# A change to a kernel

A Trainium2 kernel in raw Bass. Each change is traced through the code before it is run; then its result is given, and at the end why.

## The inputs

From the reference program:

~~~python
D_MODEL = 1024
BATCH = 1
SEQ = 512
DEPTH = 2
HEAD_DIM = 64
A_HEADS = 4
A_PATTERNS = ((128, 1), (512, 4), (2048, 16))
B_HEADS = 4
B_Q_RANK = 384
B_KV_RANK = 256
B_NOPE = 64
B_ROPE = 32
B_V = 64
C_Q_HEADS = 8
C_KV_HEADS = 2
GRID_W = 64
ROPE_THETA = 10000.0
REL_BUCKETS = 32
REL_MAX_DIST = 1024
D_FF = 4 * D_MODEL
Q_BLOCK = 128
EPS = 1e-6
NEG_BIG = -1e30
ALPHA = (2 * DEPTH) ** 0.25
BETA = (8 * DEPTH) ** -0.25
ADA_INIT = 0.1
A_W = A_HEADS * HEAD_DIM
IN_SIZES = (A_W, A_W, A_W,
            B_Q_RANK, B_KV_RANK, B_ROPE,
            C_Q_HEADS * HEAD_DIM, C_KV_HEADS * HEAD_DIM, C_KV_HEADS * HEAD_DIM)
IN_COLS = sum(IN_SIZES)
IN_SPLITS = tuple(int(v) for v in np.cumsum(IN_SIZES)[:-1])
MIX_OUT = A_W + B_HEADS * B_V + C_Q_HEADS * HEAD_DIM
kernel_name = 'hybrid_dilated_mla_axialgqa_encoder'
_drawn_inputs = setup_inputs
def setup_inputs(seed: int = 0) -> dict:
    key = jax.random.key(seed)
    ks = jax.random.split(key, 20)
    f32 = jnp.float32
    nrm = lambda k, shape, s: jax.random.normal(k, shape, f32) * s
    gain = lambda k, shape: 1.0 + 0.01 * jax.random.normal(k, shape, f32)
    return {
        'x': nrm(ks[0], (BATCH, SEQ, D_MODEL), 1.0),
        'c': nrm(ks[1], (BATCH, D_MODEL), 1.0),
        'w_ada': nrm(ks[2], (DEPTH, D_MODEL, 6 * D_MODEL), ADA_INIT * D_MODEL ** -0.5),
        'b_ada': nrm(ks[3], (DEPTH, 6 * D_MODEL), 0.01),
        'w_in': nrm(ks[4], (DEPTH, D_MODEL, IN_COLS), D_MODEL ** -0.5),
        'mla_q_norm': gain(ks[5], (DEPTH, B_Q_RANK)),
        'mla_w_uq': nrm(ks[6], (DEPTH, B_Q_RANK, B_HEADS * (B_NOPE + B_ROPE)), B_Q_RANK ** -0.5),
        'mla_kv_norm': gain(ks[7], (DEPTH, B_KV_RANK)),
        'mla_w_ukv': nrm(ks[8], (DEPTH, B_KV_RANK, B_HEADS * (B_NOPE + B_V)), B_KV_RANK ** -0.5),
        'gqa_q_norm': gain(ks[9], (DEPTH, HEAD_DIM)),
        'gqa_k_norm': gain(ks[10], (DEPTH, HEAD_DIM)),
        'rel_bias': nrm(ks[11], (REL_BUCKETS, A_HEADS), 0.5),
        'w_o': nrm(ks[12], (DEPTH, MIX_OUT, D_MODEL), BETA * MIX_OUT ** -0.5),
        'ln1_g': gain(ks[13], (DEPTH, D_MODEL)),
        'ln1_b': nrm(ks[14], (DEPTH, D_MODEL), 0.01),
        'w1': nrm(ks[15], (DEPTH, D_MODEL, D_FF), D_MODEL ** -0.5),
        'w2': nrm(ks[16], (DEPTH, D_FF, D_MODEL), BETA * D_FF ** -0.5),
        'ln2_g': gain(ks[17], (DEPTH, D_MODEL)),
        'ln2_b': nrm(ks[18], (DEPTH, D_MODEL), 0.01),
    }
def setup_inputs(seed=0):
    import zlib
    import numpy as np
    out = dict(_drawn_inputs(seed))
    spreads = {}
    factors = {'b_ada': 4.586,
     'mla_q_norm': 8.0,
     'mla_w_uq': 2.759,
     'mla_kv_norm': 8.0,
     'gqa_q_norm': 8.0,
     'gqa_k_norm': 8.0,
     'rel_bias': 3.589,
     'ln1_g': 3.778,
     'ln1_b': 3.781,
     'ln2_g': 3.9,
     'ln2_b': 3.82}
    for name, (base, spread) in spreads.items():
        noise = np.random.default_rng([zlib.crc32(name.encode()), seed]).standard_normal(out[name].shape)
        drawn = base * np.exp(spread * noise) if base else spread * noise
        out[name] = __import__('jax').numpy.asarray(drawn.astype(out[name].dtype))
    for name, factor in factors.items():
        out[name] = (out[name] * factor).astype(out[name].dtype)
    return out
~~~

## The kernel

This version passes the check below. Parts that the changes do not touch are left out, as marked.

~~~python
import concourse.bass as bass
from concourse import mybir
from contextlib import ExitStack
import numpy as np
D = 1024
S = 512
DEPTH = 2
P = 128
KT = D // P
TT = S // P
HD = 64
FF = 4 * D
GROUPS = FF // 512
RQ, RKV, NOPE, ROPE = 384, 256, 64, 32
ALPHA = (2 * DEPTH) ** 0.25
EPS = 1e-6
SC_A = HD ** -0.5
SC_B = (NOPE + ROPE) ** -0.5
RING = 8
CHUNKS = [("w_in", 1440, 384), ("w_in", 1824, 384), ("w_in", 768, 384), ("w_in", 1152, 288),
          ("w_in", 512, 256), ("w_in", 0, 512), ("w_o", 0, 512), ("w_o", 512, 512)]
C_QA, C_QKV, B_CQ, B_CKV, A_V, A_QK, WO0, WO1 = range(8)
WO_ORDER = [4, 5, 6, 7, 0, 1, 2, 3]
PRE = 8 * len(CHUNKS)
SLABS = PRE + 16 * GROUPS
NBLK = 12
AHEAD = 4
OWN = NBLK - AHEAD
ADA_LOADS = {7: [0], 8: [1], 13: [2], 17: [3], 24: [4], 26: [5], 38: [6], 42: [7], 47: [8], 49: [9], 52: [10],
             55: [11, 12, 13], 58: [14], 60: [15]}
JOBS = [("ln0", 4, 0), ("ln1", 4, 0), ("cqa", 4, 0), ("cqkv", 4, 0), ("bcq", 4, 0), ("bckv", 4, 0),
        ("tc", 4, 0), ("tk", 1, 3), ("av", 4, 0), ("tkv", 1, 2), ("ad0", 2, 0), ("aqk", 4, 0),
        ("uq", 2, 2), ("uk", 2, 0), ("bv", 4, 0), ("ad1", 2, 0), ("ad2", 2, 0),
        ("wo0", 0, 4), ("wo1", 0, 4), ("ad3", 2, 0), ("ln2", 4, 0), ("ln3", 4, 0), ("w1", 4, 0)]
JOB = {name: i for i, (name, _, _) in enumerate(JOBS)}
READY = {"ln0": 4, "ln1": 4, "tc": 4, "tk": 4, "tkv": 3, "uq": 4, "uk": 2, "bv": 4, "ln2": 4, "ln3": 4}
A_PRE = sum(a for _, a, _ in JOBS)
D_PRE = sum(d for _, _, d in JOBS)
A_LAYER = A_PRE + 4 * (GROUPS - 1) + AHEAD
D_LAYER = D_PRE + 8 * GROUPS
B_LAYER = sum(READY.values())
HEADS = [("C", h) for h in range(8)] + [("A", h) for h in range(4)] + [("B", h) for h in range(4)]
NH = len(HEADS)
KV = [i // 4 if i < 8 else i - 6 for i in range(NH)]
NKV = KV[-1] + 1
UNITS = NH * TT
T_LAG, LO_LAG, PV_LAG = 3, 4, 6
ATT_STEPS = UNITS + PV_LAG + 1
OUT_AT = [(4 + h // 2, h % 2) if m == "C" else (h // 2, h % 2) if m == "A" else (2 + h // 2, h % 2)
          for m, h in HEADS]
def a_before(name):
    return sum(a for _, a, _ in JOBS[:JOB[name]])
def d_before(name):
    return sum(d for _, _, d in JOBS[:JOB[name]])
def ready_before(name):
    return sum(READY.get(n, 0) for n, _, _ in JOBS[:JOB[name]])
def trunk(nc, t_in, out, scratch):
    F32, F32R = mybir.dt.float32, mybir.dt.float32r
    ALU, ACT, AX = mybir.AluOpType, mybir.ActivationFunctionType, mybir.AxisListType
    with ExitStack() as ctx:
        usable = nc.sbuf_usable_end - nc.sbuf_base - 1024
        arena = ctx.enter_context(nc.sbuf_tensor("arena", [P, usable // 4], F32))
        base = -(-nc.sbuf_base // 64) * 64 + 0
        start = nc.sbuf_usable_end - usable
        start = 1216
        cursor = [start]
        def keep(name, shape, dt=F32):
            n = int(np.prod(shape[1:])) * 4
            n = -(-n // 32) * 32
            t = nc.alloc_sbuf_tensor_at(name, list(shape), dt, offset=cursor[0])
            cursor[0] += n
            return t
        X = keep("X", [P, TT, D])
        hT_hi = keep("hT_hi", [P, KT, S], F32R)
# ... lines 75 to 101 left out
        u0 = cursor[0]
        def over(name, shape, at, dt=F32):
            n = int(np.prod(shape[1:])) * 4
            assert u0 + at + n <= nc.sbuf_usable_end, (name, u0 + at + n, nc.sbuf_usable_end)
            return nc.alloc_sbuf_tensor_at(name, list(shape), dt, offset=u0 + at)
        qkA = over("qkA", [P, 4, S], 0)
        qC = over("qC", [P, 4, S], 8192)
        kC = over("kC", [P, S], 16384)
        qB = over("qB", [P, 4, S], 18432)
        kB = over("kB", [P, 4, S], 26624)
        vA = over("vA", [P, TT, 256], 34816)
        vB = over("vB", [P, TT, 256], 38912)
        vC = over("vC", [P, TT, 128], 43008)
        q_hi = over("q_hi", [P, 2, S], 45056, F32R)
        q_lo = over("q_lo", [P, 2, S], 49152, F32R)
        k_hi = over("k_hi", [P, 2, S], 53248, F32R)
        k_lo = over("k_lo", [P, 2, S], 57344, F32R)
        v_hi = over("v_hi", [P, 2, TT, HD], 61440, F32R)
        v_lo = over("v_lo", [P, 2, TT, HD], 63488, F32R)
# ... lines 121 to 150 left out
        bank = [ctx.enter_context(nc.psum_tensor(f"bank{i}", [P, 512], F32)) for i in range(8)]
        def banks(job):
            return bank[4:] if job % 2 else bank[:4]
        def t_bank(u):
            return bank[(3, 4, 7)[u % 3]]
        def sem(name):
            return ctx.enter_context(nc.semaphore(name))
# ... lines 158 to 170 left out
        csq_done, cms_done, crstd_done, c_roped = map(sem, ("csq_done", "cms_done", "crstd_done", "c_roped"))
        bms_done, brstd_done, kr_roped = sem("bms_done"), sem("brstd_done"), sem("kr_roped")
        tile_done = sem("tile_done")
        x_gated = sem("x_gated")
        out_ready = sem("out_ready")
        cq_scaled, ckv_scaled = sem("cq_scaled"), sem("ckv_scaled")
        ropec_in = sem("ropec_in")
        bT_hi_done = sem("bT_hi_done")
        head_hi, head_ready, v_hi_done, v_ready = map(sem, ("head_hi", "head_ready", "v_hi_done", "v_ready"))
        scored, maxed, exped, summed, normed, transposed, pt_hi_done, pt_ready, pv_done, y_hi_done, y_ready = map(
            sem, ("scored", "maxed", "exped", "summed", "normed", "transposed", "pt_hi_done", "pt_ready",
                  "pv_done", "y_hi_done", "y_ready"))
        relu_done, h2_ready, acc_zero = sem("relu_done"), sem("h2_ready"), sem("acc_zero")
        var_ready, rstd_ready, shift_ready = sem("var_ready"), sem("rstd_ready"), sem("shift_ready")
        dve_step, pool_step = sem("dve_step"), sem("pool_step")
        passed = sem("passed")
        f32 = lambda ap: ap.bitcast(F32)
        def wait_apart(engine, semaphore, value):
            engine.wait_ge(semaphore, value)
            engine.sem_inc(passed, 1)
        MV_MEAN, MV_VAR, MV_VE, MV_RSTD, MV_SHIFT = range(5)
        block = ctx.enter_context(nc.Block())
        @block.sync
        def _(sp):
            sp.dma_start(c_col[:, 0, :], t_in["c_col"]).then_inc(c_in, 16)
            sp.dma_start(rel[:, :], t_in["rel_bias"]).then_inc(rel_in, 16)
            def ada_load(lay, col, half):
                src = t_in["w_ada"][lay, 512 * half:512 * half + 512, col].rearrange("(k p) n -> p k n", p=P)
                sp.dma_start(ada_w[:, half, :, :], src).then_inc(ada_in[half], 16)
                if half == 0:
                    sp.dma_start(ada_b[0:1, :], t_in["b_ada"][lay, :, col]).then_inc(ada_in[0], 16)
            sp.wait_ge(setup_pool, 1)
            for n in range(2 * AHEAD):
                if n >= 2:
                    sp.wait_ge(ada_half, n - 1)
                ada_load(0, slice(512 * (n // 2), 512 * (n // 2) + 512), n % 2)
                if n == 1:
                    sp.dma_start(onehot[:, :], t_in["onehot"]).then_inc(table_in, 16)
                    sp.dma_start(lncnt[:, :], t_in["lncnt"].broadcast_to([P, 1024])).then_inc(table_in, 16)
                if n == 3:
                    sp.dma_start(X[:, :, :], t_in["x"].rearrange("(t p) d -> p t d", p=P)).then_inc(x_in, 16)
                if n == 2 * AHEAD - 1:
                    sp.dma_start(ropeT[:, :, :], t_in["ropeT"]).then_inc(const_in, 16)
                    sp.dma_start(ropeK[:, :, :, :], t_in["ropeK"]).then_inc(const_in, 16)
            def slab(dst_slot, src, at):
                wait_apart(sp, slab_free, at)
                sp.dma_start(slab_raw[:, dst_slot, 0:src.shape[-1]], src).then_inc(slab_in[dst_slot], 16)
            with sp.Fori(0, DEPTH) as l:
                for i in range(PRE):
# ... lines 220 to 237 left out
                    if i == 55:
                        for h in range(4):
                            if h == 0:
                                wait_apart(sp, bank_ready, l * B_LAYER + ready_before("wo0"))
                                wait_apart(sp, head_ready, l * NH + 1)
                            else:
                                wait_apart(sp, maxed, l * UNITS + 4 * (8 + h))
                            src = bass.AP(tensor=scratch.tensor, offset=scratch.offset + h * P * 1024 + 127,
                                          ap=[[1023, P], [1, 896]])
                            sp.dma_start(band[:, :], src).then_inc(band_in, 16)
                wait_apart(sp, y_ready, l * NH + NH)
                sp.dma_start(lnrow[:, 0, :], t_in["ln_rows"][l, 0:1, :].broadcast_to([P, D])).then_inc(ln_in, 16)
                sp.dma_start(lnrow[:, 1, :], t_in["ln_rows"][l, 1:2, :].broadcast_to([P, D])).then_inc(ln_in, 16)
                def w1_slabs(g, at, slot):
                    for k in range(8):
                        slab(slot + k, t_in["w1"][l, k * P:(k + 1) * P, bass.ds(g * 512, 512)], at + k)
                def w2_slabs(g, at, slot):
                    for j in range(2):
                        for f in range(4):
                            slab(slot + 4 * j + f, t_in["w2"][l, bass.ds(g * 512 + f * P, P), 512 * j:512 * j + 512],
                                 at + 4 * j + f)
                w1_slabs(0, l * SLABS + PRE + 1, 0)
                nxt = sp.snap(1 - l)
                def ahead(b, half):
                    wait_apart(sp, ada_half, l * 2 * NBLK + b * 2 + (2 * NBLK + half - 1))
                    ada_load(nxt, bass.ds(b * 512, 512), half)
# ... lines 264 to 281 left out
                else:
                    sp.wait_ge(out_ready, t)
                sp.dma_start(out[t * P:(t + 1) * P, :], X[:, t, :]).then_inc(stored, 16)
            sp.wait_ge(stored, 16 * TT)
        @block.gpsimd
        def _(pool):
            steps = [0]
            def step(ins):
                ins.then_inc(pool_step, 1)
                steps[0] += 1
                return steps[0]
            pool.sem_inc(ln_in, 1)
            pool.memset(ada_b[:, :], 0.0).then_inc(setup_pool, 1)
            pool.memset(ones[:, :], 1.0).then_inc(setup_pool, 1)
            pool.memset(mhalf[:, :], -0.5).then_inc(setup_pool, 1)
            pool.wait_ge(setup_pool, 3)
            pool.affine_select(out=ident[:, :], in_=ones[:, :], compare_op=ALU.is_equal, fill=0.0, base=0,
                               pattern=[[-1, P]], channel_multiplier=1).then_inc(setup_pool, 1)
            pool.memset(lnrow[:, 0, :], 1.0).then_inc(setup_pool, 1)
            pool.memset(lnrow[:, 1, :], 0.0).then_inc(setup_pool, 1)
            pool.wait_ge(setup_pool, 6)
            PER = 2 * TT + TT + 2 * TT + 2 * TT + 2 + 4
            with pool.Fori(0, DEPTH) as l:
                steps[0] = 0
                def after(n):
                    pool.wait_ge(pool_step, l * PER + n)
                def affine(which, tokens_read, rows):
                    pool.wait_ge(bank_ready, tokens_read)
                    if which == 0:
                        pool.wait_ge(ln_in, l * 64 + 1)
                    else:
                        pool.wait_ge(ln_in, l * 64 + 33)
                    for t in range(TT):
                        n = step(pool.tensor_tensor(X[:, t, :], X[:, t, :], lnrow[:, 0, :], ALU.mult))
                        after(n)
                        pool.tensor_tensor(X[:, t, :], X[:, t, :], lnrow[:, 1, :], ALU.add).then_inc(x_ready, 1)
                def inv_sqrt(dst, src, n, out_sem):
                    after(step(pool.tensor_scalar(dst, src, EPS, 1.0, ALU.add, ALU.mult)))
                    pool.tensor_tensor(dst, dst, mhalf[:, 0:n], ALU.pow).then_inc(out_sem, 1)
                affine(0, l * B_LAYER + 8, 0)
                for t in range(TT):
                    wait_apart(pool, cms_done, l * TT + t + 1)
                    inv_sqrt(rms[:, t, 0:10], msq[:, t, 0:10], 10, crstd_done)
                for n in range(2 * TT):
                    wait_apart(pool, bms_done, l * 8 + n + 1)
                    j = 10 + n // TT
                    inv_sqrt(rms[:, n % TT, j:j + 1], msq[:, n % TT, j:j + 1], 1, brstd_done)
                for u in range(UNITS):
                    wait_apart(pool, summed, l * UNITS + u + 1)
                    p = prob[:, u % 4, :]
                    pool.tensor_scalar(p, p, smax[:, u % 4, 2:3], 1.0, ALU.mult, ALU.mult).then_inc(normed, 1)
                for t in range(TT):
                    wait_apart(pool, var_ready, l * 8 + t + 1)
                    inv_sqrt(mv[:, t, MV_RSTD:MV_RSTD + 1], mv[:, t, MV_VAR:MV_VAR + 1], 1, rstd_ready)
                affine(1, l * B_LAYER + B_LAYER, 1)
                pool.memset(acc[:, :, :], 0.0).then_inc(acc_zero, 1)
                for t in range(2, TT):
                    wait_apart(pool, x_ready, l * 8 + 4 + t + 1)
                    step(pool.tensor_scalar(X[:, t, :], X[:, t, :], ALPHA, 1.0, ALU.mult, ALU.mult))
                pool.wait_ge(evac_dve, l * D_LAYER + D_LAYER - 8)
                for j in range(2):
                    for t in range(2, TT):
                        xs = X[:, t, 512 * j:512 * j + 512]
                        a = acc[:, t, 512 * j:512 * j + 512]
                        after(step(pool.tensor_tensor(a, a, gate[:, 1, 512 * j:512 * j + 512], ALU.mult)))
                        pool.tensor_tensor(xs, xs, a, ALU.add).then_inc(x_gated, 1)
                pool.wait_ge(x_gated, l * 8 + 2)
                for t in range(TT):
                    pool.wait_ge(evac_dve, l * D_LAYER + D_LAYER - 8 + t + 1)
                    xs = X[:, t, 0:512]
                    pool.tensor_tensor(xs, xs, acc[:, t, 0:512], ALU.add).then_inc(x_gated, 1)
                for t in range(TT):
                    wait_apart(pool, var_ready, l * 8 + 4 + t + 1)
                    inv_sqrt(mv[:, t, MV_RSTD:MV_RSTD + 1], mv[:, t, MV_VAR:MV_VAR + 1], 1, rstd_ready)
            assert steps[0] == PER, (steps[0], PER)
            pool.wait_ge(ln_in, DEPTH * 64 + 1)
            pool.wait_ge(xhat_ready, DEPTH * 16 + 2)
            pool.tensor_tensor(X[:, 0, :], X[:, 0, :], lnrow[:, 0, :], ALU.mult).then_inc(pool_step, 1)
            pool.wait_ge(pool_step, DEPTH * PER + 1)
            pool.tensor_tensor(X[:, 0, :], X[:, 0, :], lnrow[:, 1, :], ALU.add).then_inc(x_ready, 1)
        @block.scalar
        def _(act):
# ... lines 364 to 373 left out
            with act.Fori(0, DEPTH) as l:
                def split(i, lay, slot, width):
                    act.wait_ge(slab_in[slot], (l * (SLABS // RING) + i // RING + 1) * 16 if isinstance(i, int)
                                else i)
                    act.activation(slab_hi[:, slot, 0:width], slab_raw[:, slot, 0:width], ACT.Copy
                                   ).then_inc(slab_hi_done, 1)
                def evac(dst, src, **kw):
                    act.activation(dst, src, ACT.Copy, **kw).then_inc(evac_act, 1)
                def ln_evac(job, which, first):
                    for b in range(4):
                        k = b + (4 if job in ("ln1", "ln3") else 0)
                        act.wait_ge(bank_ready, l * B_LAYER + ready_before(job) + b + 1)
                        if k == 0:
                            act.wait_ge(aff_ready, l * 2 + which + 1)
                        if k >= 2:
                            act.wait_ge(ht_ready, l * 16 + which * 8 + k - 1)
                        act.activation(tmp[:, k % 2, :], banks(JOB[job])[b][:, :], ACT.Identity,
                                       scale=aff[:, which, 0, k:k + 1], bias=aff[:, which, 1, k:k + 1]
                                       ).then_inc(evac_act, 1)
                def slab_job_done(chunk):
                    act.wait_ge(slab_free, l * SLABS + RING + 8 * (chunk + 1))
                def ada_evac(job, n):
                    for b in range(2):
                        act.wait_ge(mod_ready, l * NBLK + AHEAD + n + b + 1)
                        src = banks(JOB[job])[b]
                        if n in (0, 6):
                            evac(gate[:, n // 6, 512 * b:512 * b + 512], src[:, :], bias=1.0)
                        else:
                            c = 4 * (n - 2 + b)
                            evac(mod_m[:, c:c + 4], src[:, 0:4], bias=float(n == 4))
# ... lines 404 to 511 left out
                def v_src(i):
                    m, h = HEADS[i]
                    if m == "C":
                        return vC[:, :, 64 * (h // 4):64 * (h // 4) + 64]
                    return (vA if m == "A" else vB)[:, :, 64 * h:64 * h + 64]
                def prepare_head(i):
                    m, h = HEADS[i]
                    new = i == 0 or KV[i] != KV[i - 1]
                    s, ks = i % 2, KV[i] % 2
                    if i >= 2:
                        act.wait_ge(scored, l * UNITS + 4 * (i - 1))
                    if m == "B":
                        act.activation(k_hi[0:96, ks, :], kB[0:96, h, :], ACT.Copy)
                        act.activation(q_hi[0:96, s, :], qB[0:96, h, :], ACT.Copy).then_inc(head_hi, 1)
                        return
                    if m == "C":
                        qs, ksrc, kp = qC[:, h // 2, :], kC[:, :], 64 * (h // 4)
                    else:
                        qs, ksrc, kp = qkA[:, h // 2, :], qkA[:, 2 + h // 2, :], 64 * (h % 2)
                    qp = 64 * (h % 2)
                    if new:
                        for to in (kp, 64 - kp):
                            act.activation(k_hi[to:to + 64, ks, :], ksrc[kp:kp + 64, :], ACT.Copy)
                    act.activation(q_hi[qp:qp + 64, s, :], qs[qp:qp + 64, :], ACT.Copy).then_inc(head_hi, 1)
                act.wait_ge(evac_act, l * A_LAYER + a_before("wo0"))
                act.wait_ge(evac_dve, l * D_LAYER + d_before("wo0"))
                act.wait_ge(bank_ready, l * B_LAYER + ready_before("wo0"))
                prepare_head(0)
                for s in range(ATT_STEPS):
                    if s < UNITS:
                        m, _ = HEADS[s // TT]
                        act.wait_ge(maxed, l * UNITS + s + 1)
                        if s >= 4:
                            act.wait_ge(transposed, l * UNITS + s - 3)
                        src = prob[:, s % 4, :] if m == "A" else bank[s % 3][:, :]
                        act.activation(prob[:, s % 4, :], src, ACT.Exp, bias=smax[:, s % 4, 0:1],
                                       accum_out=smax[:, s % 4, 1:2]).then_inc(exped, 1)
                    u = s - T_LAG
                    if 0 <= u < UNITS:
                        act.wait_ge(transposed, l * UNITS + u + 1)
                        half = u // 2
                        if half >= 2 and u % 2 == 0:
                            act.wait_ge(pv_done, l * (UNITS // 2) + half - 1)
                        act.activation(pt_hi[:, half % 2, :, (u % 2) * P:(u % 2) * P + P],
                                       t_bank(u)[:, :].rearrange("p (k q) -> p k q", k=TT), ACT.Copy
                                       ).then_inc(pt_hi_done, 1)
                    i = s // TT
                    if s % TT == 1 and 2 <= i:
                        j = i - 2
                        act.wait_ge(pv_done, l * (UNITS // 2) + 2 * (j + 1))
                        kt, hf = OUT_AT[j]
                        act.activation(hT_hi[64 * hf:64 * hf + 64, kt, :], bank[5 + j % 2][0:64, :], ACT.Copy
# ... lines 564 to 566 left out
                    if s % TT == 2 and i < NH and (i == 0 or KV[i] != KV[i - 1]):
                        if i >= 2:
                            act.wait_ge(pv_done, l * (UNITS // 2) + 2 * (i - 1))
                        act.activation(v_hi[:, KV[i] % 2, :, :], v_src(i), ACT.Copy).then_inc(v_hi_done, 1)
                def normalise(n, t):
                    act.wait_ge(shift_ready, l * 8 + 4 * n + t + 1)
                    for j in range(2):
                        xs = X[:, t, 512 * j:512 * j + 512]
                        act.activation(xs, xs, ACT.Identity, scale=mv[:, t, MV_RSTD:MV_RSTD + 1],
                                       bias=mv[:, t, MV_SHIFT:MV_SHIFT + 1]).then_inc(xhat_ready, 1)
# ... lines 577 to 591 left out
                ROUND = (PRE + 8) // RING
# ... lines 593 to 620 left out
                def mod_evac(b, src):
                    act.wait_ge(mod_ready, l * NBLK + b + (NBLK + 1))
                    act.activation(mod_a[:, bass.ds(b * 4, 4)], src[:, 0:4], ACT.Copy).then_inc(evac_act, 1)
# ... lines 624 to 633 left out
        def _(dve):
# ... lines 635 to 643 left out
            SETUP_STEPS = 2 + AHEAD * 6
            def ada_piece(k, slot):
                dst = ada_sum[:, slot, :]
                return dve.scalar_tensor_tensor(
                    out=dst, in0=ada_w[:, k // 4, k % 4, :], scalar=c_col[:, 1, k:k + 1],
                    in1=ada_b[:, :] if k == 0 else dst, op0=ALU.mult, op1=ALU.add)
# ... lines 650 to 669 left out
            PER = DVE_STEPS
            with dve.Fori(0, DEPTH) as l:
                steps[0] = 0
                def now():
                    return l * PER + (SETUP_STEPS + steps[0])
                def step(ins):
                    ins.then_inc(dve_step, 1)
                    steps[0] += 1
                def settle():
                    dve.wait_ge(dve_step, now())
                def split(i, width, slot=None, at=None):
                    slot = i % RING
                    dve.wait_ge(slab_hi_done, l * SLABS + i + 1)
                    dve.tensor_tensor(slab_lo[:, slot, 0:width], slab_raw[:, slot, 0:width],
                                      f32(slab_hi[:, slot, 0:width]), ALU.subtract).then_inc(slab_lo_done, 1)
                def split_tmp(job, which):
                    for b in range(4):
                        k = b + (4 if job in ("ln1", "ln3") else 0)
                        dve.wait_ge(evac_act, l * A_LAYER + a_before(job) + b + 1)
                        step(dve.tensor_copy(hT_hi[:, k, :], tmp[:, k % 2, :]))
                        settle()
                        dve.tensor_tensor(hT_lo[:, k, :], tmp[:, k % 2, :], f32(hT_hi[:, k, :]), ALU.subtract
                                          ).then_inc(ht_ready, 1)
# ... lines 693 to 733 left out
                def scale_c(t, n, col, r):
                    r1 = rt1[:, 0:64 * n].rearrange("p (n d) -> p n d", n=n)
                    xs = cst[:, t, col:col + 64 * n].rearrange("p (n d) -> p n d", n=n)
                    return dve.tensor_tensor(xs, r1, rms[:, t, r:r + n].unsqueeze(2).broadcast_to([P, n, HD]), ALU.mult)
                dve.wait_ge(small_in, l * 32 + 32)
                dve.wait_ge(ropec_in, l * 16 + 16)
                for j in range(4):
                    g = growrow[:, 64 * j:64 * j + 64].unsqueeze(1).broadcast_to([P, TT, HD])
                    step(dve.tensor_tensor(ropeC[:, j, :, :], ropeC[:, j, :, :], g, ALU.mult))
                settle()
                for t in range(TT):
# ... lines 745 to 747 left out
                for k in range(8):
# ... lines 749 to 754 left out
                    else:
                        dve.wait_ge(crstd_done, l * TT + t + 1)
                        step(scale_c(t, 8, 0, 0))
                        settle()
                        rope_c(t, 2, 512, 2)
# ... lines 760 to 770 left out
                for b in range(2):
                    ins = dve.tensor_tensor(t2[:, :, 16 * b:16 * b + 16], kr[:, :, 16 - 16 * b:32 - 16 * b],
                                            ropeK[:, 1, :, 16 * b:16 * b + 16], ALU.mult)
                step(ins)
                settle()
                dve.tensor_tensor(kr, t1, t2, ALU.add).then_inc(kr_roped, 1)
                for b in range(3):
                    dve.wait_ge(bT_hi_done, l * 5 + b + 1)
                    dve.scalar_tensor_tensor(out=cqT_lo[:, b, :], in0=banks(JOB["tk"])[1 + b][:, :],
                                             scalar=colpack[:, 32 + b:33 + b], in1=f32(cqT_hi[:, b, :]),
                                             op0=ALU.mult, op1=ALU.subtract).then_inc(evac_dve, 1)
                for k in range(6):
                    split(40 + k, 512)
                    ada(3, k)
                for b in range(2):
                    dve.wait_ge(bT_hi_done, l * 5 + 3 + b + 1)
                    dve.scalar_tensor_tensor(out=ckvT_lo[:, b, :], in0=banks(JOB["tkv"])[b][:, :],
                                             scalar=colpack[:, 35 + b:36 + b], in1=f32(ckvT_hi[:, b, :]),
                                             op0=ALU.mult, op1=ALU.subtract).then_inc(evac_dve, 1)
                for k in range(6, 8):
                    split(40 + k, 512)
                    ada(3, k)
                dve.wait_ge(up_hi_done, l * 5 + 5)
                for j in range(5):
                    dve.tensor_tensor(u_lo[:, j, :], u_raw[:, j, :], f32(u_hi[:, j, :]), ALU.subtract
                                      ).then_inc(up_lo_done, 1)
                for k in range(8):
                    split(48 + k, 512)
                    for n in (2 * k, 2 * k + 1):
                        ada(4 + n // 8, n % 8)
                for b in range(2):
                    dve.wait_ge(bank_ready, l * B_LAYER + ready_before("uq") + 2 + b + 1)
                    ins = dve.tensor_tensor(tmp[:, b, :], banks(JOB["uq"])[2 + b][:, :], ropeT[:, b, :], ALU.mult)
                    ins.then_inc(evac_dve, 1)
                dve.wait_ge(evac_dve, l * D_LAYER + d_before("uk"))
                for h in range(4):
                    ins = dve.tensor_tensor(qB[64:96, h, :], tmp[32 * h:32 * h + 32, 0, :],
                                            tmp[32 * h:32 * h + 32, 1, :], ALU.add)
                step(ins)
                def v_src(i):
                    m, h = HEADS[i]
                    if m == "C":
                        return vC[:, :, 64 * (h // 4):64 * (h // 4) + 64]
                    return (vA if m == "A" else vB)[:, :, 64 * h:64 * h + 64]
                def prepare_head(i):
                    m, h = HEADS[i]
                    new = i == 0 or KV[i] != KV[i - 1]
                    s, ks = i % 2, KV[i] % 2
                    dve.wait_ge(head_hi, l * NH + i + 1)
                    if m == "B":
                        dve.tensor_tensor(k_lo[0:96, ks, :], kB[0:96, h, :], f32(k_hi[0:96, ks, :]), ALU.subtract)
                        dve.tensor_tensor(q_lo[0:96, s, :], qB[0:96, h, :], f32(q_hi[0:96, s, :]), ALU.subtract
                                          ).then_inc(head_ready, 1)
                        return
                    if m == "C":
                        qs, ksrc, kp = qC[:, h // 2, :], kC[:, :], 64 * (h // 4)
                    else:
                        qs, ksrc, kp = qkA[:, h // 2, :], qkA[:, 2 + h // 2, :], 64 * (h % 2)
                    qp = 64 * (h % 2)
                    if new:
                        for to in (kp, 64 - kp):
                            dve.tensor_tensor(k_lo[to:to + 64, ks, :], ksrc[kp:kp + 64, :],
                                              f32(k_hi[kp:kp + 64, ks, :]), ALU.subtract)
                    dve.tensor_tensor(q_hi[64 - qp:128 - qp, s, :], qs[qp:qp + 64, :],
                                      f32(q_hi[qp:qp + 64, s, :]), ALU.subtract).then_inc(head_ready, 1)
                prepare_head(0)
                for s in range(ATT_STEPS):
                    if s < UNITS:
                        m, h = HEADS[s // TT]
                        dve.wait_ge(scored, l * UNITS + s + 1)
                        if s >= 4:
                            dve.wait_ge(exped, l * UNITS + s - 3)
                        if m == "A":
                            qt = s % TT
                            if qt == 0:
                                dve.wait_ge(band_in, (l * 4 + h + 1) * 16)
                            wait_apart(dve, transposed, l * UNITS + s - 3)
                            step(dve.tensor_tensor_reduce(prob[:, s % 4, :], bank[s % 3][:, :],
                                                          band[:, 384 - P * qt:896 - P * qt], 1.0, -3.0e38,
                                                          ALU.add, ALU.max, smax[:, s % 4, 3:4]))
                            settle()
                            dve.tensor_scalar(smax[:, s % 4, 0:1], smax[:, s % 4, 3:4], -1.0, None, ALU.mult
                                              ).then_inc(maxed, 1)
                        else:
                            dve.tensor_reduce(smax[:, s % 4, 0:1], bank[s % 3][:, :], AX.X, ALU.max, negate=True
                                              ).then_inc(maxed, 1)
                    u = s - 1
                    if 0 <= u < UNITS:
                        dve.wait_ge(exped, l * UNITS + u + 1)
                        if u >= 4:
                            dve.wait_ge(normed, l * UNITS + u - 3)
                        dve.reciprocal(smax[:, u % 4, 2:3], smax[:, u % 4, 1:2]).then_inc(summed, 1)
                    u = s - LO_LAG
                    if 0 <= u < UNITS:
                        half = u // 2
                        dve.wait_ge(pt_hi_done, l * UNITS + u + 1)
                        cols = slice((u % 2) * P, (u % 2) * P + P)
                        dve.tensor_tensor(pt_lo[:, half % 2, :, cols],
                                          t_bank(u)[:, :].rearrange("p (k q) -> p k q", k=TT),
                                          f32(pt_hi[:, half % 2, :, cols]), ALU.subtract).then_inc(pt_ready, 1)
                    i = s // TT
                    if s % TT == 2 and 2 <= i:
                        j = i - 2
                        dve.wait_ge(y_hi_done, l * NH + j + 1)
                        kt, hf = OUT_AT[j]
                        dve.tensor_tensor(hT_lo[64 * hf:64 * hf + 64, kt, :], bank[5 + j % 2][0:64, :],
                                          f32(hT_hi[64 * hf:64 * hf + 64, kt, :]), ALU.subtract).then_inc(y_ready, 1)
                    if s % TT == 1 and i + 1 < NH:
                        prepare_head(i + 1)
                    if s % TT == 3 and i < NH and (i == 0 or KV[i] != KV[i - 1]):
                        dve.wait_ge(v_hi_done, l * NKV + KV[i] + 1)
                        dve.tensor_tensor(v_lo[:, KV[i] % 2, :, :], v_src(i), f32(v_hi[:, KV[i] % 2, :, :]),
                                          ALU.subtract).then_inc(v_ready, 1)
                def evac_at(n, j, t):
                    return l * D_LAYER + ((d_before("wo0") if n == 0 else D_LAYER - 8) + 4 * j + t)
                def residual(set_, n, j, t):
                    xs = X[:, t, 512 * j:512 * j + 512]
                    dve.tensor_tensor(tmp[:, t % 2, :], set_[t][:, :], gate[:, n, 512 * j:512 * j + 512],
                                      ALU.mult).then_inc(evac_dve, 1)
                    dve.wait_ge(evac_dve, evac_at(n, j, t) + 1)
                    step(dve.scalar_tensor_tensor(out=xs, in0=xs, scalar=ALPHA if n == 0 else 1.0,
                                                  in1=tmp[:, t % 2, :], op0=ALU.mult, op1=ALU.add))
                    settle()
                    step(dve.bn_stats(stats[:, t, 6 * j:6 * j + 6], xs))
                def moments(t):
                    wait_apart(dve, dve_step, now())
                    dve.bn_aggr(mv[:, t, 0:2], stats[:, t, :].rearrange("p (c s) -> p c s", c=2)).then_inc(var_ready, 1)
                def tile_ready(n, t, done_at):
                    if t < TT - 1:
                        dve.wait_ge(tile_done, l * 6 + 3 * n + t + 1)
                    else:
                        dve.wait_ge(slab_free, done_at)
                def shift(n, t):
                    dve.wait_ge(rstd_ready, l * 8 + 4 * n + t + 1)
                    dve.tensor_scalar(mv[:, t, MV_SHIFT:MV_SHIFT + 1], mv[:, t, 0:1], mv[:, t, MV_RSTD:MV_RSTD + 1],
                                      -1.0, ALU.mult, ALU.mult).then_inc(shift_ready, 1)
                dve.wait_ge(evac_act, l * A_LAYER + a_before("wo0"))
                step(dve.tensor_tensor(aff[:, 1, 1, :], colpack[:, 8:16], mod_m[:, 8:16], ALU.mult))
                dve.tensor_tensor(aff[:, 1, 0, :], colpack[:, 0:8], mod_m[:, 8:16], ALU.mult)
                settle()
# ... lines 911 to 930 left out
                for i in range(70, 72):
                    split(i, 512)
                def split_at(slot, at):
                    dve.wait_ge(slab_hi_done, at)
                    dve.tensor_tensor(slab_lo[:, slot, :], slab_raw[:, slot, :], f32(slab_hi[:, slot, :]),
                                      ALU.subtract).then_inc(slab_lo_done, 1)
                def square_relu(u, f, at):
                    dve.wait_ge(evac_act, at)
                    step_g(dve.tensor_tensor(sqr[:, f % 2, :], relu[:, f % 2, :], relu[:, f % 2, :], ALU.mult))
                    step_g(dve.tensor_copy(h2_hi[:, u, f, :], sqr[:, f % 2, :]))
                    dve.tensor_tensor(h2_lo[:, u, f, :], sqr[:, f % 2, :], f32(h2_hi[:, u, f, :]), ALU.subtract
                                      ).then_inc(h2_ready, 1)
                group_steps = [0, 0]
                def step_g(ins):
                    ins.then_inc(dve_step, 1)
                    group_steps[0] += 1
                    dve.wait_ge(dve_step, l * PER + group_steps[1] + (SETUP_STEPS + steps[0] + group_steps[0]))
                for k in range(4):
                    split_at(k, l * SLABS + (PRE + 8 + k + 1))
# ... lines 950 to 955 left out
                def add_up(set_, j, gm, done):
                    dve.wait_ge(slab_free, done)
                    for t in range(TT):
                        dst = acc[:, t, 512 * j:512 * j + 512]
                        dve.tensor_tensor(dst, set_[t][:, :], dst, ALU.add).then_inc(evac_dve, 1)
                def ada_next(b, u):
                    if u == 0:
                        dve.wait_ge(mod_ready, l * NBLK + b + NBLK)
                    dve.wait_ge(ada_in[u], (l * NBLK + b + (NBLK + 1)) * (16 if u else 32))
                    dve.wait_ge(ada_half, l * 2 * NBLK + b * 2 + (2 * NBLK + u))
                    for k in range(4 * u, 4 * u + 4):
                        ins = ada_piece(k, 0)
                        if k % 4 < 3:
                            step_g(ins)
                        else:
                            ins.then_inc(ada_half, 1)
                GS = 3 + 8
# ... lines 973 to 1037 left out
            for t in range(1, TT):
                dve.wait_ge(xhat_ready, DEPTH * 16 + 2 * t + 2)
                dve.tensor_tensor(X[:, t, :], X[:, t, :], lnrow[:, 0, :], ALU.mult).then_inc(dve_step, 1)
                dve.wait_ge(dve_step, DEPTH * PER + SETUP_STEPS + t)
                dve.tensor_tensor(X[:, t, :], X[:, t, :], lnrow[:, 1, :], ALU.add).then_inc(out_ready, 1)
        @block.tensor
        def _(pe):
            pe.sem_inc(slab_free, RING)
            pe.wait_ge(setup_pool, 4)
            def mod_cols(dst, src):
                for c in range(4):
                    ins = pe.matmul(dst[:, c:c + 1], src[:, P * c:P * c + P], ones[:, 0:1], start=True, stop=True)
                ins.then_inc(mod_ready, 1)
# ... lines 1051 to 1060 left out
            with pe.Fori(0, DEPTH) as l:
                def free_after(job):
                    j = JOB[job]
                    a = a_before(job) - (JOBS[j - 1][1] if j >= 1 else 0)
                    d = d_before(job) - (JOBS[j - 1][2] if j >= 1 else 0)
                    if a:
                        pe.wait_ge(evac_act, l * A_LAYER + a)
                    if d:
                        pe.wait_ge(evac_dve, l * D_LAYER + d)
                def three(dst, a_hi, a_lo, w_hi, w_lo, first, last):
                    pe.matmul(dst, a_hi, w_hi, start=first, stop=False)
                    pe.matmul(dst, a_hi, w_lo, start=False, stop=False)
                    return pe.matmul(dst, a_lo, w_hi, start=False, stop=last)
                def slab_ready(at):
                    pe.wait_ge(slab_hi_done, at)
                    pe.wait_ge(slab_lo_done, at)
                def by_token(set_, slot, width, a_hi, a_lo, first, last):
                    for t in range(TT):
                        ins = three(set_[t][:, 0:width], a_hi[:, t * P:(t + 1) * P], a_lo[:, t * P:(t + 1) * P],
                                    slab_hi[:, slot, 0:width], slab_lo[:, slot, 0:width], first, last)
                    ins.then_inc(slab_free, 1)
                def by_column(set_, slot, a_hi, a_lo, first, last):
                    for c in range(4):
                        ins = three(set_[c][:, :], slab_hi[:, slot, c * P:(c + 1) * P],
                                    slab_lo[:, slot, c * P:(c + 1) * P], a_hi, a_lo, first, last)
                    ins.then_inc(slab_free, 1)
                def transpose_x(job, which):
                    free_after(job)
                    k0 = 4 if job in ("ln1", "ln3") else 0
                    for b in range(4):
                        for t in range(TT):
                            if b == 0:
                                pe.wait_ge(xhat_ready, l * 16 + 8 * which + 2 * t + (2 if k0 else 1))
                            ins = pe.transpose(banks(JOB[job])[b][:, t * P:(t + 1) * P],
                                               X[:, t, (k0 + b) * P:(k0 + b + 1) * P], ident[:, :])
                        ins.then_inc(bank_ready, 1)
# ... lines 1097 to 1108 left out
                def by_tile(set_, slabs, done):
                    for t in range(TT):
                        for n, (slot, at, a_hi, a_lo) in enumerate(slabs):
                            if t == 0:
                                slab_ready(at)
                            ins = three(set_[t][:, :], a_hi[:, t * P:(t + 1) * P], a_lo[:, t * P:(t + 1) * P],
                                        slab_hi[:, slot, :], slab_lo[:, slot, :], n == 0, n == len(slabs) - 1)
                            if t == TT - 1:
                                ins.then_inc(slab_free, 1)
                        if t < TT - 1:
                            ins.then_inc(done, 1)
                def ada_job(job, n):
                    free_after(job)
                    for b in range(2):
                        pe.wait_ge(ada_half, l * 2 * NBLK + 2 * (AHEAD + n + b) + 2)
                        src, dst = ada_sum[:, (n + b) % 4, :], banks(JOB[job])[b]
                        if n in (0, 6):
                            pe.matmul(dst[:, :], ones[:, :], src, start=True, stop=True).then_inc(mod_ready, 1)
                        else:
                            mod_cols(dst, src)
# ... lines 1129 to 1192 left out
                def score(u):
                    i, qt = divmod(u, TT)
                    m, _ = HEADS[i]
                    if qt == 0:
                        pe.wait_ge(head_ready, l * NH + i + 1)
                    if u >= 3:
                        pe.wait_ge(exped, l * UNITS + u - 2)
                    dst = bank[u % 3][:, :]
                    q = slice(qt * P, qt * P + P)
# ... lines 1202 to 1209 left out
                for s in range(ATT_STEPS):
# ... lines 1211 to 1213 left out
                    if 0 <= u < UNITS:
                        pe.wait_ge(normed, l * UNITS + u + 1)
                        if u >= 3:
                            pe.wait_ge(pt_ready, l * UNITS + u - 2)
                        for k in range(TT):
                            ins = pe.transpose(t_bank(u)[:, k * P:(k + 1) * P], prob[:, u % 4, k * P:(k + 1) * P],
# ... lines 1220 to 1222 left out
                    if s >= PV_LAG and not odd and half < UNITS // 2:
                        i = half // 2
                        pe.wait_ge(pt_ready, l * UNITS + 2 * half + 2)
                        pe.wait_ge(v_ready, l * NKV + KV[i] + 1)
                        if half % 2 == 0 and i >= 2:
                            pe.wait_ge(y_ready, l * NH + i - 1)
                        dst = bank[5 + i % 2][0:64, (half % 2) * 256:(half % 2) * 256 + 256]
                        vs, ps = KV[i] % 2, half % 2
# ... lines 1231 to 1233 left out
                        ins.then_inc(pv_done, 1)
                pe.wait_ge(y_ready, l * NH + NH)
                chunk_job("wo0", WO0, 512)
                free_after("wo1")
# ... lines 1238 to 1248 left out
                def ada_ahead(b, dst):
                    pe.wait_ge(ada_half, l * 2 * NBLK + b * 2 + (2 * NBLK + 2))
                    mod_cols(dst, ada_sum[:, 0, :])
                def w2_half(set_, gm, u, j, at, mod=None):
                    for f in range(4):
                        slab_ready(at + f + 1)
                        for t in range(TT):
                            if mod is not None and f == 0 and t == TT - 1:
                                pe.wait_ge(evac_act, mod)
                            ins = three(set_[t][:, :], h2_hi[:, u, f, t * P:(t + 1) * P],
                                        h2_lo[:, u, f, t * P:(t + 1) * P], slab_hi[:, 4 * j + f, :],
                                        slab_lo[:, 4 * j + f, :], f == 0, f == 3)
                        ins.then_inc(slab_free, 1)
# ... lines 1262 to 1287 left out
DVE_STEPS = 233
def _tables():
    f = np.float32
    tok = np.arange(S)
    def ang(pos, dim):
        inv = f(10000.0) ** (-np.arange(0, dim, 2, dtype=f) / f(dim))
        return (pos.astype(f)[:, None] * inv[None, :]).astype(f)
    def rot(a):
        c, s = np.cos(a).astype(f), np.sin(a).astype(f)
        return np.concatenate([c, c], -1), np.concatenate([-s, s], -1)
# ... lines 1298 to 1304 left out
    ropeT = np.stack([np.tile(cb.T, (4, 1)), np.tile(sb_.T, (4, 1))], 1) * f(SC_B)
# ... lines 1306 to 1314 left out
def kernel(x, c, w_ada, b_ada, w_in, mla_q_norm, mla_w_uq, mla_kv_norm, mla_w_ukv, gqa_q_norm, gqa_k_norm,
# ... lines 1316 to 1341 left out
    for name, a in arrays.items():
        a = np.ascontiguousarray(a)
        maps[f"in_{name}"] = a
        t_in[name] = nc.dram_tensor(f"in_{name}", a.shape, mybir.dt.from_np(a.dtype), kind="ExternalInput").ap()
    out = nc.dram_tensor("out_x", (S, D), mybir.dt.float32, kind="ExternalOutput").ap()
    scratch = nc.dram_tensor("bias_rows", (4, P, 1024), mybir.dt.float32).ap()
# ... lines 1348 to 1351 left out
~~~

## The check

Each version is built for the chip and then run in the instruction-level simulator with its race detector on. The run must end, and the outputs must be finite and agree with the reference within bounds. A version can fail by a data race, a semaphore race, a deadlock, NaN or inf, wrong values, a read of memory that it has not written, or a refusal by the build. The simulator fills memory that was never written with NaN and refuses most reads of bytes that still belong to an earlier tile.

## Change 1, to the kernel above

~~~diff
--- before.py
+++ after.py
@@ -43,6 +43,7 @@
 NH = len(HEADS)
 KV = [i // 4 if i < 8 else i - 6 for i in range(NH)]
 NKV = KV[-1] + 1
+LOW_PARTS = [2 if m == "B" else 3 if i == 0 or KV[i] != KV[i - 1] else 1 for i, (m, _) in enumerate(HEADS)]
 UNITS = NH * TT
 T_LAG, LO_LAG, PV_LAG = 3, 4, 6
 ATT_STEPS = UNITS + PV_LAG + 1
@@ -189,6 +190,25 @@
             engine.wait_ge(semaphore, value)
             engine.sem_inc(passed, 1)
         MV_MEAN, MV_VAR, MV_VE, MV_RSTD, MV_SHIFT = range(5)
+        def head_low_parts(engine, i):
+            m, h = HEADS[i]
+            new = i == 0 or KV[i] != KV[i - 1]
+            s, ks = i % 2, KV[i] % 2
+            if m == "B":
+                yield engine.tensor_tensor(k_lo[0:96, ks, :], kB[0:96, h, :], f32(k_hi[0:96, ks, :]), ALU.subtract)
+                yield engine.tensor_tensor(q_lo[0:96, s, :], qB[0:96, h, :], f32(q_hi[0:96, s, :]), ALU.subtract)
+                return
+            if m == "C":
+                qs, ksrc, kp = qC[:, h // 2, :], kC[:, :], 64 * (h // 4)
+            else:
+                qs, ksrc, kp = qkA[:, h // 2, :], qkA[:, 2 + h // 2, :], 64 * (h % 2)
+            qp = 64 * (h % 2)
+            if new:
+                for to in (kp, 64 - kp):
+                    yield engine.tensor_tensor(k_lo[to:to + 64, ks, :], ksrc[kp:kp + 64, :],
+                                               f32(k_hi[kp:kp + 64, ks, :]), ALU.subtract)
+            yield engine.tensor_tensor(q_hi[64 - qp:128 - qp, s, :], qs[qp:qp + 64, :],
+                                       f32(q_hi[qp:qp + 64, s, :]), ALU.subtract)
         block = ctx.enter_context(nc.Block())
         @block.sync
         def _(sp):
@@ -300,7 +320,7 @@
             pool.memset(lnrow[:, 0, :], 1.0).then_inc(setup_pool, 1)
             pool.memset(lnrow[:, 1, :], 0.0).then_inc(setup_pool, 1)
             pool.wait_ge(setup_pool, 6)
-            PER = 2 * TT + TT + 2 * TT + 2 * TT + 2 + 4
+            PER = 2 * TT + TT + 2 * TT + 2 * TT + 2 + 4 + sum(LOW_PARTS[1:]) - (NH - 1)
             with pool.Fori(0, DEPTH) as l:
                 steps[0] = 0
                 def after(n):
@@ -318,6 +338,13 @@
                 def inv_sqrt(dst, src, n, out_sem):
                     after(step(pool.tensor_scalar(dst, src, EPS, 1.0, ALU.add, ALU.mult)))
                     pool.tensor_tensor(dst, dst, mhalf[:, 0:n], ALU.pow).then_inc(out_sem, 1)
+                def low_part(i, parts, at):
+                    ins = next(parts)
+                    if at == LOW_PARTS[i] - 1:
+                        ins.then_inc(head_ready, 1)
+                        pool.wait_ge(head_ready, l * NH + i + 1)
+                    else:
+                        after(step(ins))
                 affine(0, l * B_LAYER + 8, 0)
                 for t in range(TT):
                     wait_apart(pool, cms_done, l * TT + t + 1)
@@ -326,10 +353,23 @@
                     wait_apart(pool, bms_done, l * 8 + n + 1)
                     j = 10 + n // TT
                     inv_sqrt(rms[:, n % TT, j:j + 1], msq[:, n % TT, j:j + 1], 1, brstd_done)
+                pool.wait_ge(head_ready, l * NH + 1)
+                pool.wait_ge(head_hi, l * NH + 2)
+                parts = head_low_parts(pool, 1)
+                for at in range(LOW_PARTS[1]):
+                    low_part(1, parts, at)
                 for u in range(UNITS):
                     wait_apart(pool, summed, l * UNITS + u + 1)
                     p = prob[:, u % 4, :]
                     pool.tensor_scalar(p, p, smax[:, u % 4, 2:3], 1.0, ALU.mult, ALU.mult).then_inc(normed, 1)
+                    i, at = divmod(u + 1, TT)
+                    if i and i + 1 < NH:
+                        if at == 0:
+                            pool.wait_ge(head_hi, l * NH + i + 2)
+                            parts = head_low_parts(pool, i + 1)
+                        if at < LOW_PARTS[i + 1]:
+                            pool.wait_ge(normed, l * UNITS + u + 1)
+                            low_part(i + 1, parts, at)
                 for t in range(TT):
                     wait_apart(pool, var_ready, l * 8 + t + 1)
                     inv_sqrt(mv[:, t, MV_RSTD:MV_RSTD + 1], mv[:, t, MV_VAR:MV_VAR + 1], 1, rstd_ready)
@@ -812,28 +852,10 @@
                     if m == "C":
                         return vC[:, :, 64 * (h // 4):64 * (h // 4) + 64]
                     return (vA if m == "A" else vB)[:, :, 64 * h:64 * h + 64]
-                def prepare_head(i):
-                    m, h = HEADS[i]
-                    new = i == 0 or KV[i] != KV[i - 1]
-                    s, ks = i % 2, KV[i] % 2
-                    dve.wait_ge(head_hi, l * NH + i + 1)
-                    if m == "B":
-                        dve.tensor_tensor(k_lo[0:96, ks, :], kB[0:96, h, :], f32(k_hi[0:96, ks, :]), ALU.subtract)
-                        dve.tensor_tensor(q_lo[0:96, s, :], qB[0:96, h, :], f32(q_hi[0:96, s, :]), ALU.subtract
-                                          ).then_inc(head_ready, 1)
-                        return
-                    if m == "C":
-                        qs, ksrc, kp = qC[:, h // 2, :], kC[:, :], 64 * (h // 4)
-                    else:
-                        qs, ksrc, kp = qkA[:, h // 2, :], qkA[:, 2 + h // 2, :], 64 * (h % 2)
-                    qp = 64 * (h % 2)
-                    if new:
-                        for to in (kp, 64 - kp):
-                            dve.tensor_tensor(k_lo[to:to + 64, ks, :], ksrc[kp:kp + 64, :],
-                                              f32(k_hi[kp:kp + 64, ks, :]), ALU.subtract)
-                    dve.tensor_tensor(q_hi[64 - qp:128 - qp, s, :], qs[qp:qp + 64, :],
-                                      f32(q_hi[qp:qp + 64, s, :]), ALU.subtract).then_inc(head_ready, 1)
-                prepare_head(0)
+                dve.wait_ge(head_hi, l * NH + 1)
+                for ins in head_low_parts(dve, 0):
+                    pass
+                ins.then_inc(head_ready, 1)
                 for s in range(ATT_STEPS):
                     if s < UNITS:
                         m, h = HEADS[s // TT]
@@ -875,8 +897,6 @@
                         kt, hf = OUT_AT[j]
                         dve.tensor_tensor(hT_lo[64 * hf:64 * hf + 64, kt, :], bank[5 + j % 2][0:64, :],
                                           f32(hT_hi[64 * hf:64 * hf + 64, kt, :]), ALU.subtract).then_inc(y_ready, 1)
-                    if s % TT == 1 and i + 1 < NH:
-                        prepare_head(i + 1)
                     if s % TT == 3 and i < NH and (i == 0 or KV[i] != KV[i - 1]):
                         dve.wait_ge(v_hi_done, l * NKV + KV[i] + 1)
                         dve.tensor_tensor(v_lo[:, KV[i] % 2, :, :], v_src(i), f32(v_hi[:, KV[i] % 2, :, :]),
~~~

### Trace

1. Hunks in order.
   - `LOW_PARTS`: instruction count per head.
   - `head_low_parts(engine, i)`: generator for the low halves. It writes `k_lo`, `q_lo`, `q_hi[64-qp:...]` and reads `qC`, `kC`, `qkA`, `qB`, `kB`, `k_hi`, `q_hi`.
   - Pool `PER`: grows by `sum(LOW_PARTS[1:]) - (NH - 1)`.
   - `low_part`: increments `head_ready` on the last part, `pool_step` on the others.
   - Pool body: head 1 before the unit loop, heads 2 to 15 inside it, with waits on `head_ready`, `head_hi`, `normed`.
   - DVE: `prepare_head` goes; head 0 stays through the generator. The call at `s % TT == 1` goes.

2. Does `LOW_PARTS` match the yields? KV is 0,0,0,0,1,1,1,1,2,...,9. Head 0: new, 3. Heads 1-3: 1. Head 4: 3. Heads 5-7: 1. Heads 8-11: KV differs each time, 3. Heads 12-15: B, 2. The generator yields two for B, two plus one for new, one otherwise. The last yield is always q, so `head_ready` rides on the final instruction. It matches.

3. Does the `PER` assertion hold? Old steps: affine 4, cms 4, bms 8, moments 4, affine 4, scale 2, gate 4, moments 4 = 34; the old formula gives 8+4+8+8+2+4 = 34. New: heads 1-15 have 3·1 + 3 + 3·1 + 4·3 + 4·2 = 29 parts, less 15 final ones, 14 steps. The formula adds 29-15 = 14, giving 48. Each `after(n)` waits on `l*PER+n`, and the tail uses `DEPTH * PER + 1`. Consistent. On DVE the old `prepare_head` called no `step`, so `DVE_STEPS` needs no change.

4. Unit loop trips. `divmod(u+1, 4)`: u=0..2 gives i=0, skipped. u=3: i=1, at=0, waits `head_hi >= l*16+3`, head 2, one part. u=11: i=3, head 4, parts at u=11,12,13. u=55: i=14, head 15, parts at u=55,56. u=59: i=15, skipped. u=63: i=16, skipped. All of 1 to 15 are covered once, each within four trips.

5. Can Pool's wait for `head_hi` deadlock? At u=4i-1 Pool has issued `normed` up to count 4i, then waits for head i+1's high part. The Act call site for later heads lies in an omitted line, but the old DVE code waited for the same increment at the end of s=4i+1, before the `maxed` count 4i+3 that Act needs at s=4i+2. So Act must issue it by s=4i+1. Up to there Act needs `transposed` at most 4i-1 (T_LAG 3), so `normed` at most 4i-1: given. It also needs `maxed` 4i+2, hence `scored` 4i+2. PE cannot place the transpose of unit 4i before score 4i+1, because `summed` for unit 4i is issued in DVE trip 4i+1 after `scored` 4i+2. Act's `pv_done` wait is 2i-2, which needs `pt_ready` 4i-4, also behind. DVE at s=4i+1 needs `normed` 4i-3. No cycle. For head 1: Act reaches s=1 with no transposed wait (s<4, u<0), so `head_hi` 2 arrives while Pool holds all normalising.

6. Can PE starve for `head_ready`? Score 4i+4 needs head i+1. Its last part follows normalisation of unit 4i+1 at worst, which needs `summed` 4i+2, in DVE trip 4i+2: `scored` 4i+3, `exped` 4i+2, both earlier than score 4i+4. In an A trip DVE also waits for `transposed` 4i-1, unit 4i-2, whose `normed` was given. The exact PE loop placement is left out; with scores first and transposes lagging by one to three units this arrives in time.

7. Who wrote the data Pool reads? For head 1, `pool.wait_ge(head_ready, l * NH + 1)` follows DVE's head 0 increment. DVE issued the `qB[64:96]` add and everything else earlier on its FIFO queue, so later B heads are covered. `head_hi` from Act follows its evacuations, and Act had waited on `evac_act`, `evac_dve` and `bank_ready` before `prepare_head(0)`. That last one also covers PE reads of whatever shared the overlay bytes.

8. Write-after-read on slots. Head i+1 reuses q slot (i+1)%2, read by scores of head i-1. Act waits `scored >= l*UNITS + 4*i` before its increment, and Pool waits on that increment. k slot: head 8 (KV 2) reuses slot 0 of heads 0-3; `scored` 28 covers them. Head 9 (KV 3) reuses slot 1 of heads 4-7; `scored` 32 covers heads 0-7. Head 12 (KV 6) replaces KV 4 of head 10; `scored` 44 covers it. Act's next write to a slot waits for scores that waited on `head_ready`, hence after Pool's read. Closed.

9. Same-engine hazards on Pool. The Trainium skill warns that consecutive Pool instructions are no barrier between its cores. The parts write disjoint bytes; none reads another's output, and each is waited for by `after` or `head_ready`. The q part reads partitions qp and writes 64-qp, disjoint ranges. `prob` normalising is separate.

10. Semaphore race on `head_ready` with two incrementers? Layer 0: DVE makes 1; Pool waits for 1 before making 2 and then waits for each of its own. Layer 1: DVE's 17 comes after DVE saw `scored` 64, which PE gave after waiting `head_ready` 16. SP's wait on `l*NH+1` is met only by DVE's increment, as before. Ordered.

11. What did the removed DVE increments order for PE? Bank reuse in `score` rests on `exped`, and Act had waited `maxed`; transposes rest on `pt_ready`, products on `v_ready` and `y_ready`. Head 0's increment is still DVE's. DVE's removed waits on `head_hi` guarded only the moved reads; its `v_lo` and `hT_lo` work waits `v_hi_done` and `y_hi_done`. Next-layer writes to `qC` and its like come after scores of head 15, hence after Pool's reads.

12. Operand legality. All operands are SBUF, which GpSimd may use; none is PSUM. Subtract is elementwise. Outputs are F32R, as on DVE. Some outputs start at partition 64 with inputs at 0 or the reverse; the skill places each Pool core on its native 16 partitions and does not say a shifted output is refused. This stays a residual doubt, not a fault shown.

13. Weighing. No race, no cycle and no count error follows from the printed lines. The riskiest new access is Pool's write of `q_hi[64 - qp:128 - qp, s, :]` into a slot PE may still read; `pool.wait_ge(head_hi, l * NH + i + 2)`, behind Act's `scored` wait, closes it. The forecast is a pass, with the shifted partitions on GpSimd and the unseen PE loop as remaining risk.

Verdict before the run: it passes the check (chance of passing: 82 in 100).

### Result

The version passed the check.

## Why change 1 passed

A near version failed with a data race:

~~~text
RaceCondition: Serialization hazard (Pool instruction with Q7 core 0 reading SBUF partitions 64-79 then Pool instruction with Q7 core 4 reading SBUF partitions 64-79): the earlier instruction is Pool instruction #45 and engine Pool is only synchronized with Pool instructions through #44 when the current instruction issues; two Q7 cores both reading, or both writing, the same 16 SBUF partitions at the same time can corrupt data and hang the Pool engine (seen on trn2 hardware). Make the Pool engine wait for the earlier instruction's completion before it issues the current one.
Earlier instruction:
[cut]
~~~

From that version to this one:

~~~diff
--- before.py
+++ after.py
@@ -321,5 +321,5 @@
             pool.memset(lnrow[:, 1, :], 0.0).then_inc(setup_pool, 1)
             pool.wait_ge(setup_pool, 6)
-            PER = 2 * TT + TT + 2 * TT + 2 * TT + 2 + 4
+            PER = 2 * TT + TT + 2 * TT + 2 * TT + 2 + 4 + sum(LOW_PARTS[1:]) - (NH - 1)
             with pool.Fori(0, DEPTH) as l:
                 steps[0] = 0
@@ -339,4 +339,11 @@
                     after(step(pool.tensor_scalar(dst, src, EPS, 1.0, ALU.add, ALU.mult)))
                     pool.tensor_tensor(dst, dst, mhalf[:, 0:n], ALU.pow).then_inc(out_sem, 1)
+                def low_part(i, parts, at):
+                    ins = next(parts)
+                    if at == LOW_PARTS[i] - 1:
+                        ins.then_inc(head_ready, 1)
+                        pool.wait_ge(head_ready, l * NH + i + 1)
+                    else:
+                        after(step(ins))
                 affine(0, l * B_LAYER + 8, 0)
                 for t in range(TT):
@@ -349,7 +356,7 @@
                 pool.wait_ge(head_ready, l * NH + 1)
                 pool.wait_ge(head_hi, l * NH + 2)
-                for ins in head_low_parts(pool, 1):
-                    pass
-                ins.then_inc(head_ready, 1)
+                parts = head_low_parts(pool, 1)
+                for at in range(LOW_PARTS[1]):
+                    low_part(1, parts, at)
                 for u in range(UNITS):
                     wait_apart(pool, summed, l * UNITS + u + 1)
@@ -362,7 +369,6 @@
                             parts = head_low_parts(pool, i + 1)
                         if at < LOW_PARTS[i + 1]:
-                            ins = next(parts)
-                            if at == LOW_PARTS[i + 1] - 1:
-                                ins.then_inc(head_ready, 1)
+                            pool.wait_ge(normed, l * UNITS + u + 1)
+                            low_part(i + 1, parts, at)
                 for t in range(TT):
                     wait_apart(pool, var_ready, l * 8 + t + 1)
~~~

The easiest break is on Pool. `low_part` reads and writes operands that start at partition 64, while the normalising `pool.tensor_scalar(p, p, ...)` covers `prob` from partition 0. Pool's Q7 cores are counted from the operand's start, a settled fact. In head 1, qp is 64, so core 0 reads 64-79. The first normalise has core 4 read 64-79.

The message states the rule: two cores must not both read, or both write, the same 16 partitions at the same time. Disjoint bytes do not help.

The near version attached `ins.then_inc(head_ready, 1)` without a Pool wait. `summed` for unit 0 says nothing of head 1's part. The message has core 0 then core 4, "synchronized with Pool instructions through #44". Head 1's part followed by unit 0's normalise is the likely pair, since the message does not name it.

Here `pool.wait_ge(head_ready, l * NH + i + 1)` waits for a last part and `after(step(ins))` for the others. The opposite order, a normalise and then a part, is held by `pool.wait_ge(normed, l * UNITS + u + 1)`. Removing that line alone is not run. The enlarged `PER` keeps the `pool_step` counts true. In the kernel before the change DVE did these parts, so Pool had no such pair.

On a chip. No chip run of this version is shown, and a pass in the simulator leaves that open.

The trace in hindsight. The outcome was right, but the deciding hazard was closed on a wrong ground. Step 9 cites the waits, yet tests only for shared bytes and dismisses the normalise. "`prob` normalising is separate" is false: it spans partitions 0-127, and its core 4 meets core 0 of a part starting at 64.

Step 12's "each Pool core on its native 16 partitions" is false for operands starting at 64, where core 0 takes 64-79. Step 13 therefore names the wrong riskiest access, the `q_hi` slot reuse.

The counts recompute: 29 parts, 14 added steps, `PER` 48, heads 2 to 15 in the loop, `scored` 28, 32 and 44. Step 5 rested partly on left-out Act lines and step 6 on the unseen PE loop; the pass settles both for the simulator, and also that shifted operands are accepted.

To carry over. When work with operands starting at partition 64 moves to Pool beside full-height Pool instructions, map cores from each operand's start and check for a Pool wait on completion in both directions, even where the bytes are disjoint.
